# A change to a kernel

A Trainium2 kernel in Tile for eight cores. Each change is traced through the code before it is run; then its result is given, and at the end why.

## The inputs

From the reference program:

~~~python
D_MODEL = 1024
BATCH = 1
SEQ = 2048
DEPTH = 1
CHUNK = 64
QBLOCK = 128
EPS = 1e-6
NEG_INF = -1e30
DA_HEADS = 4
DA_QK_DIM = 64
DA_V_DIM = 128
DA_WIDTH = DA_HEADS * DA_V_DIM
GDN_HEADS = 4
GDN_K_DIM = 128
GDN_V_DIM = 128
GDN_WIDTH = GDN_HEADS * GDN_V_DIM
CONV_K = 4
GDN_CONV_DIM = 2 * GDN_HEADS * GDN_K_DIM + GDN_HEADS * GDN_V_DIM
N_BRANCH = 2
N_GROUPS = 4
EXPERTS_PER_GROUP = 8
N_EXPERTS = N_GROUPS * EXPERTS_PER_GROUP
TOP_K = 2
D_EXPERT = 512
MOE_BLOCK = 128
IN_SPLITS = [DA_HEADS * 2 * DA_QK_DIM, DA_HEADS * 2 * DA_QK_DIM, DA_HEADS * DA_V_DIM,
             GDN_HEADS * GDN_K_DIM, GDN_HEADS * GDN_K_DIM, GDN_HEADS * GDN_V_DIM, GDN_HEADS * GDN_V_DIM,
             GDN_HEADS, GDN_HEADS, N_BRANCH * D_MODEL]
D_IN = sum(IN_SPLITS)
kernel_name = 'hybrid_diffattn_gdn_hmoe_adaln'
~~~

The reference program's inputs, by name, type and shape, before any split over the cores:

~~~text
x: bfloat16 [1, 2048, 1024]
c: bfloat16 [1, 1024]
w_ada: bfloat16 [1, 1024, 6144]
b_ada: bfloat16 [1, 6144]
norm1_gain: bfloat16 [1, 1024]
w_in: bfloat16 [1, 1024, 5640]
da_q_norm: bfloat16 [1, 64]
da_k_norm: bfloat16 [1, 64]
da_lambda_q1: bfloat16 [1, 64]
da_lambda_k1: bfloat16 [1, 64]
da_lambda_q2: bfloat16 [1, 64]
da_lambda_k2: bfloat16 [1, 64]
da_out_norm: bfloat16 [1, 128]
gdn_conv: bfloat16 [1, 4, 1536]
gdn_a_log: bfloat16 [1, 4]
gdn_dt_bias: bfloat16 [1, 4]
gdn_out_norm: bfloat16 [1, 128]
w_branch_a: bfloat16 [1, 512, 1024]
w_branch_b: bfloat16 [1, 512, 1024]
w_out: bfloat16 [1, 1024, 1024]
norm2_gain: bfloat16 [1, 1024]
w_group: bfloat16 [1, 1024, 4]
b_group: bfloat16 [1, 4]
w_router: bfloat16 [1, 1024, 32]
b_router: bfloat16 [1, 32]
w1: bfloat16 [1, 32, 1024, 512]
w3: bfloat16 [1, 32, 1024, 512]
w2: bfloat16 [1, 32, 512, 1024]
~~~

## The kernel

This version passes the check below. Parts that the changes do not touch are left out, as marked.

~~~python
import math
import numpy as np
import ml_dtypes
import concourse.bass as bass
from concourse import mybir
from concourse.kernels.custom_comms import mesh
F = mybir.dt.float32
H = mybir.dt.float16
FR = mybir.dt.float32r
B = mybir.dt.bfloat16
I32 = mybir.dt.int32
U32 = mybir.dt.uint32
ACT = mybir.ActivationFunctionType
OP = mybir.AluOpType
AX = mybir.AxisListType
G8 = [list(range(8))]
EPS = 1e-6
def input_shard_spec():
    c8 = ("core_a", "core_b", "hbm")
    return {"w_ada": (None, None, c8), "b_ada": (None, c8)}
def _consts():
    i = np.arange(128)
# ... lines 23 to 40 left out
    m = np.zeros((8, 128, 256), np.float32)
    sl = np.zeros((8, 1, 4096), np.float32)
    kpos = (np.arange(8)[:, None, None] * 128 + np.arange(2)[None, :, None] * 1024 + np.arange(128)[None, None, :]).reshape(8, 256)
    for r in range(8):
        slope = 2.0 ** (-8.0 * (r // 2 + 1) / 4)
# ... lines 46 to 51 left out
        sl[r, 0] = row.reshape(-1)
# ... lines 53 to 62 left out
def kernel(tc, ins, outs):
    nc = tc.nc
    dbg = {o.name: o for o in outs[1:]}
    V, S, T, P = nc.vector, nc.scalar, nc.tensor, nc.gpsimd
    pid = nc.partition_id()
# ... lines 68 to 76 left out
    es = ExitStack()
    with es:
        pc = es.enter_context(tc.sbuf_pool(name="pc", bufs=1))
        ps = es.enter_context(tc.psum_pool(name="ps", bufs=1))
        def psum(shape, dt=F, tag="mm", name="pst"):
            return ps.tile(shape, dt, tag=tag, bufs={"mm": 4, "tp": 2, "at": 2}[tag], name=name)
        rows = pc.tile([96, 128], B, name="rows")
# ... lines 84 to 89 left out
        csb = pc.tile([128, 1280], B, name="csb")
        nc.sync.dma_start(csb[:], d_cb[:, :])
        wada = pm.tile([128, 8, 768], B, name="wada")
        wsrc = ins["w_ada"][0].rearrange("(k p) f -> p k f", p=128)
        for hh in range(2):
            nc.sync.dma_start(wada[:, hh * 4:hh * 4 + 4, :], wsrc[:, hh * 4:hh * 4 + 4, :])
        cst = pc.tile([128, 642], F, name="cst")
        nc.sync.dma_start(cst[:], d_cf[:, :])
        misc = pc.tile([128, 8], F, name="misc")
        nc.sync.dma_start(misc[:], d_misc[bass.ds(pid, 1), :, :].rearrange("o p f -> p (o f)"))
        xo = pc.tile([128, 2, 1024], B, name="xo")
        xh = pm.tile([8, 1024], B, name="xh")
# ... lines 102 to 113 left out
        identr = pc.tile([128, 128], FR, name="identr")
        V.tensor_copy(identr[:], identb)
        identh = pc.tile([128, 128], H, name="identh")
        V.tensor_copy(identh[:], identb)
        onesr = csb[:, 1024:1152]
        ones2r = pc.tile([128, 2], FR, name="ones2r")
        V.tensor_copy(ones2r[:], csb[:, 1024:1026])
        half2r = pc.tile([128, 2], FR, name="half2r")
        V.tensor_copy(half2r[:], cst[:, 640:642])
        negh = pc.tile([128, 1], F, name="negh")
        V.memset(negh[:], -0.5)
        def rsq(dst, src, eps):
            V.tensor_scalar(dst, src, eps, None, OP.add)
            P.tensor_tensor(dst, dst, negh[0:dst.shape[0], :].to_broadcast(list(dst.shape)), OP.pow)
        cols = pc.tile([128, 96], F, name="cols")
# ... lines 129 to 137 left out
        modc = pc.tile([128, 48], F, name="modc")
        th = pm.tile([128, 8], F, name="th")
        S.activation(th[:], cols[:, 0:8], ACT.Tanh, scale=0.5)
        sc = pm.tile([128, 8], F, name="sc")
        V.scalar_tensor_tensor(sc[:], th[:], 1.0, cols[:, 0:8], OP.add, OP.mult)
        V.tensor_scalar(sc[:], sc[:], 0.5, None, OP.mult)
        s2 = pm.tile([128, 8, 2], B, name="s2")
# ... lines 145 to 150 left out
        m6 = pm.tile([128, 6], F, name="m6")
        m12 = pm.tile([128, 12], F, name="m12")
# ... lines 153 to 156 left out
        m8 = pm.tile([128, 8, 6], F, name="m8")
        mesh.tile_mesh_allgather_device(tc, m8[:], m6[:], "R P F -> S P R F", replica_groups=G8)
        V.tensor_copy(modc[:], m8[:].rearrange("p r j -> p (r j)"))
        A1 = pc.tile([128, 8], F, name="A1")
        V.scalar_tensor_tensor(A1[:], modc[:, 8:16], 1.0, cols[:, 14:22], OP.add, OP.mult)
        V.tensor_scalar(A1[:], A1[:], 32.0, None, OP.mult)
        A2 = pc.tile([128, 8], F, name="A2")
        es_r = ExitStack()
        recv = es_r.enter_context(tc.sbuf_pool(name="recv", bufs=1))
        RA = recv.tile([97, 8, 512], FR, name="RA")
        RV = recv.tile([128, 8, 260], H, name="RV")
        RB = recv.tile([128, 8, 512], H, name="RB")
        RG = recv.tile([128, 8, 2], F, name="RG")
        zt = pc.tile([128, 2, 512], F, name="zt")
        gt = pc.tile([128, 2, 2048], H, name="gt")
        es_w = ExitStack()
        pw = es_w.enter_context(tc.sbuf_pool(name="pw", bufs=1))
        hT = pw.tile([128, 8, 2, 132], H, name="hT")
        def xnorm(dst, src, n):
            junk = pm.tile([128, 1024], F, tag="junk", bufs=1, name="junk")
            ss = pm.tile([128, 1], F, tag="ss", bufs=3, name="ss")
            S.activation(junk[0:n, :], src, ACT.Square, accum_out=ss[0:n, :])
            rsq(ss[0:n, :], ss[0:n, :], 1024 * EPS)
            S.activation(dst, src, ACT.Copy, scale=ss[0:n, 0:1])
        xn = pm.tile([128, 2, 1024], F, name="xn")
        xhn = pm.tile([8, 1024], F, name="xhn")
# ... lines 183 to 204 left out
        V.tensor_scalar(A2[:], A2[:], 32.0, None, OP.mult)
        es_m.close()
        pC = es.enter_context(tc.sbuf_pool(name="pC", bufs=1, side="right"))
        recvC = pC.tile([128, 8, 384], H, name="recvC")
        es_s = ExitStack()
        psnd = es_s.enter_context(tc.sbuf_pool(name="psnd", bufs=1, side="right"))
        def load_cols(c0, n=512):
            wf = pw.tile([128, 8, 512], B, tag="wf", bufs=6, name="wf")
            for hh in range(2):
                nc.sync.dma_start(wf[:, hh * 4:hh * 4 + 4, 0:n], w_in[hh * 512:(hh + 1) * 512, c0:c0 + n].rearrange("(k p) f -> p k f", p=128))
            return wf
        def tokmm(wf, n, t):
            pq = psum([128, 512], tag="mm")
            for k in range(8):
                T.matmul(pq[:, 0:n], hT[:, k, t, 4:132], wf[:, k, 0:n], start=(k == 0), stop=(k == 7))
            return pq
        sendB = psnd.tile([128, 8, 512], H, tag="send", name="sendB")
        sendG = psnd.tile([128, 8, 2], F, name="sendG")
        for sec in range(3):
            wf = load_cols(1536 + sec * 512)
            if sec < 2:
                psc = psum([128, 4, 2, 2], tag="tp")
                si4 = pw.tile([128, 4, 256], F, tag="si4", bufs=2, name="si4")
            for hd in range(4):
# ... lines 229 to 232 left out
                y = pw.tile([128, 2, 128], F, tag="y", bufs=2, name="y")
# ... lines 234 to 236 left out
                tt = pw.tile([128, 256], F, tag="tt", bufs=2, name="tt")
                yf = y[:].rearrange("p t f -> p (t f)")
                S.activation(tt[:], yf, ACT.Tanh, scale=0.5)
                if sec < 2:
                    V.scalar_tensor_tensor(si4[:, hd, :], tt[:], 1.0, yf, OP.add, OP.mult)
                    sq = pw.tile([128, 256], FR, tag="sq", bufs=2, name="sq")
# ... lines 243 to 245 left out
                else:
                    sv = pw.tile([128, 256], H, tag="sv", bufs=2, name="sv")
# ... lines 248 to 252 left out
            if sec < 2:
                rq = pw.tile([128, 8], F, tag="rq", bufs=2, name="rq")
                rsq(rq[:], psc[:, :, :, 0].rearrange("p h t -> p (h t)"), 4 * EPS)
                rqr = pw.tile([128, 8], FR, tag="rqr", bufs=2, name="rqr")
# ... lines 257 to 270 left out
        dta = pw.tile([128, 2, 4], B, name="dta")
        nc.sync.dma_start(dta[:, 0, :], ins["gdn_dt_bias"][0, :].partition_broadcast(128))
        nc.sync.dma_start(dta[:, 1, :], ins["gdn_a_log"][0, :].partition_broadcast(128))
        ea = pw.tile([128, 4], F, name="ea")
        S.activation(ea[:], dta[:, 1, :], ACT.Exp)
        bg = pw.tile([128, 2, 8], F, name="bg")
# ... lines 277 to 279 left out
        beta = pw.tile([128, 2, 4], F, name="beta")
        S.activation(beta[:], bg[:, :, 0:4], ACT.Tanh, scale=0.5)
        V.tensor_scalar(beta[:], beta[:], 0.5, 0.5, OP.mult, OP.add)
        zz = pw.tile([128, 2, 4], F, name="zz")
        for t in range(2):
            V.tensor_tensor(zz[:, t, :], bg[:, t, 4:8], dta[:, 0, :], OP.add)
        az = pw.tile([128, 2, 4], F, name="az")
# ... lines 287 to 297 left out
        sendV = psnd.tile([128, 8, 260], H, name="sendV")
# ... lines 299 to 309 left out
        sendQ = psnd.tile([64, 8, 512], FR, tag="send", name="sendQ")
        wqk = [load_cols(0), load_cols(512)]
        wfs = pw.tile([128, 8, 8, 2, 64], B, name="wfs")
        for qk in range(2):
            (V, P)[qk].tensor_copy(wfs[:, :, :, qk, :], wqk[qk][:].rearrange("p k (s d) -> p k s d", d=64))
        for g in range(2):
            raw4 = pw.tile([128, 4, 256], F, tag="si4", bufs=2, name="raw4")
            psc = psum([128, 4, 2, 2], tag="tp")
            for s in range(4):
# ... lines 319 to 323 left out
                sq = pw.tile([128, 256], FR, tag="sq", bufs=2, name="sq")
# ... lines 325 to 327 left out
            rq = pw.tile([128, 16], F, tag="rq", bufs=2, name="rq")
            rsq(rq[:], psc[:].rearrange("p s t e -> p (s t e)"), 64 * EPS)
            rqr = pw.tile([128, 16, 64], FR, tag="rqr2", bufs=1, name="rqr2")
# ... lines 331 to 343 left out
        for t in range(2):
            pq = tokmm(wf, 512, t)
            tt = pw.tile([128, 512], F, tag="tz", bufs=2, name="tz")
# ... lines 347 to 349 left out
        for c in range(4):
            wf = load_cols(3592 + c * 512)
            for t in range(2):
                pq = tokmm(wf, 512, t)
                tt = pw.tile([128, 512], F, tag="tz", bufs=2, name="tz")
                S.activation(tt[:], pq[:], ACT.Tanh, scale=0.5)
                V.tensor_scalar(gt[:, t, c * 512:(c + 1) * 512], tt[:], 0.5, 0.5, OP.mult, OP.add)
        es_w.close()
        nlam = pc.tile([128, 1], F, name="nlam")
        with tc.sbuf_pool(name="plam", bufs=1) as pl:
            lt = pl.tile([128, 4, 64], B, name="lt")
            for n, nm in enumerate(("da_lambda_q1", "da_lambda_k1", "da_lambda_q2", "da_lambda_k2")):
                nc.sync.dma_start(lt[:, n, :], ins[nm][0, :].partition_broadcast(128))
            pr = pl.tile([128, 2, 64], F, name="pr")
            V.tensor_tensor(pr[:], lt[:, 0::2, :], lt[:, 1::2, :], OP.mult)
            sm = pl.tile([128, 2], F, name="sm")
            V.tensor_reduce(sm[:], pr[:], AX.X, OP.add)
            ex = pl.tile([128, 2], F, name="ex")
# ... lines 368 to 378 left out
        sendC = psnd.tile([128, 8, 384], H, tag="send", name="sendC")
# ... lines 380 to 383 left out
        be, gg = RG[:, :, 0], RG[:, :, 1]
        gcl = pg.tile([128, 16], F, name="gcl")
        gc, gl = gcl[:, 0:8], gcl[:, 8:16]
        onesf = pg.tile([128, 128], F, name="onesf")
        V.memset(onesf[:], 1.0)
        gh = pg.tile([128, 2, 8], F, name="gh")
        for a in range(2):
            V.tensor_scalar(gh[:, a, :], gg, hm[a], None, OP.mult)
        ggc = pg.tile([128, 8], F, name="ggc")
# ... lines 393 to 397 left out
        egl = pg.tile([128, 2, 8], F, name="egl")
        V.tensor_copy(gcl[:], p1[:, 0:16])
        S.activation(egl[:].rearrange("p a t -> p (a t)"), p1[:, 16:32], ACT.Exp)
        ngc = pg.tile([128, 8], F, name="ngc")
        V.tensor_scalar(ngc[:], gc, -1.0, None, OP.mult)
        egc = pg.tile([128, 8], F, name="egc")
        S.activation(egc[:], gc, ACT.Exp)
        bex = pg.tile([128, 8], F, name="bex")
        V.tensor_tensor(bex[:], be, egc[:], OP.mult)
        kdx = pg.tile([128, 8], F, name="kdx")
        V.tensor_tensor(kdx[:], gl, gc, OP.subtract)
        S.activation(kdx[:], kdx[:], ACT.Exp)
        QD = pg.tile([128, 8, 128], FR, name="QD")
        KV = pg.tile([128, 8, 256], FR, name="KV")
        QK = pg.tile([128, 8, 128], FR, name="QK")
        kd = pg.tile([128, 8, 128], FR, name="kd")
        TT = pg.tile([128, 8, 128], FR, name="TT")
        es_g2 = ExitStack()
        pg2 = es_g2.enter_context(tc.sbuf_pool(name="pg2", bufs=1, side="right"))
        LT = pg2.tile([128, 8, 128], F, name="LT")
        Tm = pg2.tile([128, 8, 128], FR, name="Tm")
# ... lines 419 to 421 left out
        for t in range(8):
# ... lines 423 to 427 left out
            er = pg2.tile([128, 128], F, tag="er", bufs=2, name="er")
            S.activation(er[:], pgc[:, 0:128], ACT.Exp)
            DT = pg2.tile([128, 128], F, tag="DT", bufs=2, name="DT")
# ... lines 431 to 441 left out
        for n in range(6):
            for q4 in range(2):
                sl4 = slice(q4 * 4, q4 * 4 + 4)
                LM = pg2.tile([128, 4, 128], FR, tag="LM", bufs=2, name="LM")
# ... lines 446 to 449 left out
                X = pg2.tile([128, 4, 128], FR, tag="X", bufs=2, name="X")
# ... lines 451 to 462 left out
        uu = pg3.tile([128, 8, 128], FR, name="uu")
        uh = pg3.tile([128, 8, 2, 128], FR, name="uh")
        AT = pg3.tile([128, 16, 128], FR, name="AT")
        G = pg3.tile([128, 8, 128], FR, name="G")
        St = pg3.tile([128, 17, 256], FR, name="St")
        for t in range(8):
            pu = psum([128, 256], tag="mm")
            T.matmul(pu[:], TT[:, t, :], KV[:, t, :], start=True, stop=True)
            w2 = pg3.tile([128, 2, 128], FR, tag="w2", bufs=2, name="w2")
            wf_ = pg3.tile([128, 128], FR, tag="wf_", bufs=2, name="wf_")
# ... lines 473 to 491 left out
        SE = pg3.tile([128, 8, 128], F, name="SE")
# ... lines 493 to 503 left out
        Sin = pg3.tile([128, 128], FR, name="Sin")
# ... lines 505 to 511 left out
        with tc.sbuf_pool(name="pat", bufs=1) as pt_:
            am = pt_.tile([128, 256], B, name="am")
            nc.sync.dma_start(am[:], d_cm[bass.ds(pid, 1), :, :].rearrange("o p f -> p (o f)"))
            mx = pt_.tile([128, 16, 4], F, name="mx")
            nm = pt_.tile([128, 16], F, name="nm")
            V.memset(mx[:], -3e38)
            def grp(n, off, c, m):
                t, r0 = c // 2, (c % 2) * 4
                return RA[0:n, r0:r0 + m, off + t * 128:off + t * 128 + 128]
            for g in range(4):
# ... lines 522 to 534 left out
                nr = pt_.tile([4, 128], FR, tag="nr", bufs=2, name="nr")
                V.tensor_copy(nr[:], ptr[:])
                nc.sync.dma_start(grp(97, 0, g, 4)[96:97].bitcast(F), nr[:].bitcast(F))
                PT = []
                for kt in range(4 * g + 4):
# ... lines 540 to 545 left out
                    e = pt_.tile([128, 512], H, tag="PT%d" % (kt % 16), bufs=1, name="PT")
                    S.activation(e[:, d * 128:512], pq[:, d * 128:512], ACT.Exp)
                    PT.append(e)
                for rr_ in range(4):
# ... lines 550 to 553 left out
                    il = pt_.tile([128, 1], F, tag="il", bufs=3, name="il")
# ... lines 555 to 559 left out
        es_s.close()
        es_r.close()
        if "d_C" in dbg:
            nc.sync.dma_start(dbg["d_C"][:, :, :], recvC[:])
        if "stop2" in dbg:
            return
        d_y = nc.dram_tensor("d_y", [2048, 1024], B)
        zr = pc.tile([128, 1024], B, name="zr")
        V.memset(zr[:], 0.0)
        for hh in range(4):
            nc.sync.dma_start(d_y[hh * 512:(hh + 1) * 512, :].rearrange("(c p) f -> p c f", p=128), zr[:].unsqueeze(1).to_broadcast([128, 4, 1024]))
        rall = pc.tile([128, 8, 8], F, name="rall")
        gidx = pc.tile([128, 4], U32, name="gidx")
        px1 = es.enter_context(tc.sbuf_pool(name="px1", bufs=1))
        x1 = px1.tile([128, 2, 1024], F, name="x1")
        g2b = px1.tile([128, 1024], F, name="g2b")
        d_h = nc.dram_tensor("d_h", [256, 1024], B)
        d_hall = nc.dram_tensor("d_hall", [2048, 1024], B)
        d_yr = nc.dram_tensor("d_yr", [2048, 1024], B)
        d_o = nc.dram_tensor("d_o", [256, 1024], B)
        d_oall = nc.dram_tensor("d_oall", [2048, 1024], B)
        with tc.sbuf_pool(name="po", bufs=1) as po_:
            def loadw(ap, kk, name):
                wb = po_.tile([128, kk, 1024], B, name=name)
                nc.sync.dma_start(wb[:], ap.rearrange("(k p) f -> p k f", p=128))
                return wb
            wa = loadw(ins["w_branch_a"][0], 4, "wa")
            wbb = loadw(ins["w_branch_b"][0], 4, "wbb")
            wo = loadw(ins["w_out"][0], 8, "wo")
            g1b = po_.tile([128, 1024], F, name="g1b")
            for dst, c0 in ((g1b, 16), (g2b, 40)):
                for hh in range(2):
                    pb = psum([128, 512], tag="mm")
                    for k in range(4):
                        T.matmul(pb[:, k * 128:(k + 1) * 128], modc[:, c0 + hh * 4 + k:c0 + hh * 4 + k + 1].to_broadcast([128, 128]), ident, start=True, stop=True)
                    V.tensor_copy(dst[:, hh * 512:(hh + 1) * 512], pb[:])
            wr = po_.tile([128, 8, 36], B, name="wr")
            nc.scalar.dma_start(wr[:, :, 0:32], ins["w_router"][0].rearrange("(k p) f -> p k f", p=128))
            nc.scalar.dma_start(wr[:, :, 32:36], ins["w_group"][0].rearrange("(k p) f -> p k f", p=128))
            wrf = po_.tile([128, 8, 36], F, name="wrf")
            V.tensor_copy(wrf[:], wr[:])
            rb = po_.tile([128, 36], B, name="rb")
            nc.scalar.dma_start(rb[:, 0:32], ins["b_router"][0, :].partition_broadcast(128))
            nc.scalar.dma_start(rb[:, 32:36], ins["b_group"][0, :].partition_broadcast(128))
            oaT = po_.tile([128, 4, 256], H, name="oaT")
            obT = po_.tile([128, 4, 256], H, name="obT")
            rv = recvC[:].rearrange("p (h m) f -> p h m f", m=2)
            for t in range(2):
                oa = po_.tile([128, 4, 128], F, tag="oa", bufs=2, name="oa")
                V.scalar_tensor_tensor(oa[:], rv[:, :, 1, t * 128:t * 128 + 128], nlam[:, 0:1], rv[:, :, 0, t * 128:t * 128 + 128], OP.mult, OP.add)
                ob = po_.tile([128, 4, 128], F, tag="ob", bufs=2, name="ob")
                V.tensor_copy(ob[:], rv[:, :, t, 256:384])
                ss = po_.tile([128, 8], F, tag="ss8", bufs=2, name="ss8")
                sq = po_.tile([128, 8, 128], F, tag="sq8", bufs=1, name="sq8")
# ... lines 614 to 617 left out
                fin = po_.tile([128, 8], F, tag="fin", bufs=2, name="fin")
# ... lines 619 to 629 left out
            mT = po_.tile([128, 8, 256], H, name="mT")
            for t in range(2):
                mg = po_.tile([128, 1024], H, tag="mg", bufs=2, name="mg")
                for c in range(2):
# ... lines 634 to 639 left out
                    tmp = po_.tile([128, 512], F, tag="tmp", bufs=2, name="tmp")
# ... lines 641 to 648 left out
            h2T = po_.tile([128, 8, 256], F, name="h2T")
            xb = po_.tile([128, 2, 1024], B, name="xb")
            pay = po_.tile([128, 2, 4], F, name="pay")
            gxf = po_.tile([128, 4], F, name="gxf")
            for t in range(2):
# ... lines 654 to 660 left out
                junk = po_.tile([128, 1024], B, tag="junk2", bufs=2, name="junk2")
                ss = po_.tile([128, 1], F, tag="ssx", bufs=2, name="ssx")
                S.activation(junk[:], x1[:, t, :], ACT.Square, accum_out=ss[:])
                rsq(ss[:], ss[:], 1024 * EPS)
                xn2 = po_.tile([128, 1024], F, tag="xn2", bufs=1, name="xn2")
                S.activation(xn2[:], x1[:, t, :], ACT.Copy, scale=ss[:, 0:1])
                V.tensor_copy(xb[:, t, :], xn2[:])
                for hh in range(2):
                    pt = psum([128, 4, 128], tag="tp")
                    for k in range(4):
                        T.transpose(pt[:, k, :], xn2[:, (hh * 4 + k) * 128:(hh * 4 + k + 1) * 128], ident)
                    for k in range(4):
                        kk = hh * 4 + k
# ... lines 674 to 677 left out
                lg = po_.tile([128, 36], F, tag="lg", bufs=2, name="lg")
                V.tensor_tensor(lg[:], pl_[:], rb[:], OP.add)
                sm = po_.tile([128, 12], F, tag="rsm", bufs=2, name="rsm")
# ... lines 681 to 687 left out
                v8 = po_.tile([128, 8], F, tag="v8", bufs=2, name="v8")
                i8 = po_.tile([128, 8], U32, tag="i8", bufs=2, name="i8")
# ... lines 690 to 698 left out
                e7 = po_.tile([128, 2], U32, tag="e7", bufs=2, name="e7")
# ... lines 700 to 702 left out
            pidx = po_.tile([128, 1], F, name="pidx")
            V.tensor_copy(pidx[:], csb[:, 1168:1169])
            V.tensor_scalar(gxf[:], gxf[:], pidx[:, 0:1], None, OP.add)
            V.tensor_copy(gidx[:], gxf[:])
            nc.sync.dma_start(d_h[:, :].rearrange("(t p) f -> p t f", p=128), xb[:])
            mesh.tile_mesh_allgather_device(tc, rall[:], pay[:].rearrange("p t f -> p (t f)"), "R P F -> S P R F", replica_groups=G8)
            mesh.tile_mesh_allgather_device(tc, d_hall[:, :], d_h[:, :], replica_groups=G8)
        if "d_x1" in dbg:
            nc.sync.dma_start(dbg["d_x1"][:, :, :], x1[:])
            nc.sync.dma_start(dbg["d_rall"][:, :, :], rall[:])
        if "stop3" in dbg:
            return
        NB = 8
        with tc.sbuf_pool(name="pe", bufs=1) as pe:
            w1 = pe.tile([128, 32, 512], B, name="w1")
            w3 = pe.tile([128, 32, 512], B, name="w3")
            w2 = pe.tile([128, 16, 1024], B, name="w2")
            for j in range(4):
                nc.sync.dma_start(w1[:, j * 8:(j + 1) * 8, :], ins["w1"][0, bass.ds(pid + 8 * j, 1), :, :].rearrange("o (k p) f -> p (o k) f", p=128))
                nc.scalar.dma_start(w3[:, j * 8:(j + 1) * 8, :], ins["w3"][0, bass.ds(pid + 8 * j, 1), :, :].rearrange("o (k p) f -> p (o k) f", p=128))
                nc.sync.dma_start(w2[:, j * 4:(j + 1) * 4, :], ins["w2"][0, bass.ds(pid + 8 * j, 1), :, :].rearrange("o (k p) f -> p (o k) f", p=128))
            rl = rall[:].rearrange("p r (t f) -> p (r t) f", f=4)
            M4 = pe.tile([128, 4, 16], F, name="M4")
            tmpm = pe.tile([128, 16], F, name="tmpm")
            wt = pe.tile([128, 16], F, name="wt")
            V.memset(wt[:], 0.0)
            for j in range(4):
# ... lines 730 to 732 left out
                for msk, wcol in ((M4[:, j, :], 2), (tmpm[:], 3)):
                    tw = pe.tile([128, 16], F, tag="tw", bufs=2, name="tw")
# ... lines 735 to 737 left out
            onesf = pe.tile([128, 128], F, name="onesf2")
# ... lines 739 to 743 left out
            tot = pe.tile([128, 64], F, name="tot")
            V.tensor_copy(tot[:], pp[:, 64:128])
            d0 = pe.tile([128, 4, 16], F, name="d0")
            V.memset(d0[:], 1.0)
            V.memset(d0[:, :, 0:1], 0.0)
            inc = pe.tile([128, 4, 16], F, name="inc")
            V.tensor_tensor_scan(inc[:].rearrange("p j t -> p (j t)"), d0[:].rearrange("p j t -> p (j t)"), tot[:], 0.0, OP.mult, OP.add)
            nblk = pe.tile([128, 4], F, name="nblk")
            cmpt = pe.tile([128, 4, 16], F, name="cmpt")
            thr = pe.tile([128, 16], F, name="thr")
# ... lines 754 to 756 left out
            bend = pe.tile([128, 4], F, name="bend")
            one4 = pe.tile([128, 4], F, name="one4")
            V.memset(one4[:], 1.0)
            V.tensor_tensor_scan(bend[:], one4[:], nblk[:], 0.0, OP.mult, OP.add)
            bst = pe.tile([128, 4], F, name="bst")
            V.tensor_tensor(bst[:], bend[:], nblk[:], OP.subtract)
            V.tensor_scalar(bst[:], bst[:], 128.0, None, OP.mult)
            pos = pe.tile([128, 4, 16], F, name="pos")
# ... lines 765 to 769 left out
            gs = pe.tile([128, 16], F, name="gs")
            V.tensor_reduce(gs[:], pos[:].rearrange("p j t -> p t j"), AX.X, OP.add)
            V.tensor_scalar(gs[:], gs[:], -1.0, None, OP.add)
            bex_ = pe.tile([128, 20, 4], F, name="bex_")
            V.tensor_tensor(bex_[:], cst[:, 512:532].unsqueeze(2).to_broadcast([128, 20, 4]), bend[:].unsqueeze(1).to_broadcast([128, 20, 4]), OP.is_ge)
            be_ = pe.tile([128, 24], F, name="be_")
            V.tensor_reduce(be_[:, 0:20], bex_[:], AX.X, OP.add)
            V.tensor_scalar(be_[:, 0:20], be_[:, 0:20], 3.0, None, OP.min)
            V.tensor_scalar(be_[:, 20:21], bend[:, 3:4], float(-NB), 0.0, OP.add, OP.max)
            bei = pe.tile([128, 24], I32, name="bei")
            V.tensor_copy(bei[:, 0:21], be_[:, 0:21])
            vals = pe.tile([128, 16, 5], B, name="vals")
            V.tensor_copy(vals[:, :, 0], csb[:, 1152:1168])
            V.tensor_copy(vals[:, :, 1], csb[:, 1168:1169].to_broadcast([128, 16]))
            V.tensor_copy(vals[:, :, 2], wt[:])
            V.tensor_tensor(vals[:, :, 3], wt[:], vals[:, :, 2], OP.subtract)
            V.memset(vals[:, :, 4], 1.0)
            iob = pe.tile([128, 128], B, name="iob")
            V.tensor_copy(iob[:], cst[:, 512:640])
            def block(b, dyn=None):
                sh = pe.tile([128, 16], B, tag="sh", bufs=2, name="sh")
                if dyn is None:
                    V.tensor_scalar(sh[:], gs[:], float(-128 * b), None, OP.add)
                    ev = nc.values_load(bei[0:1, b:b + 1], engines=[mybir.EngineType.PE], min_val=0, max_val=3, skip_runtime_bounds_check_because="clamped to 0..3 above")
                else:
                    V.tensor_tensor(sh[:], gs[:], dyn[0].to_broadcast([128, 16]), OP.add)
                    ev = dyn[1]
                OH = pe.tile([128, 16, 128], B, tag="OH", bufs=2, name="OH")
                V.tensor_tensor(OH[:], iob[:].unsqueeze(1).to_broadcast([128, 16, 128]), sh[:].unsqueeze(2).to_broadcast([128, 16, 128]), OP.is_equal)
                pv = psum([128, 8], tag="tp")
                for t in range(16):
                    T.matmul(pv[:, 0:5], OH[:, t, :], vals[:, t, :], start=(t == 0), stop=(t == 15))
                sl = pe.tile([128, 8], F, tag="sl", bufs=3, name="sl")
                V.tensor_copy(sl[:, 0:5], pv[:, 0:5])
                V.tensor_scalar(sl[:, 5:6], sl[:, 0:1], 128.0, sl[:, 1:2], OP.mult, OP.add)
                V.tensor_scalar(sl[:, 6:7], sl[:, 4:5], -4096.0, 4096.0, OP.mult, OP.add)
                V.tensor_tensor(sl[:, 6:7], sl[:, 6:7], sl[:, 5:6], OP.add)
                V.tensor_tensor(sl[:, 7:8], sl[:, 2:3], sl[:, 3:4], OP.add)
                si = pe.tile([128, 2], U32, tag="si", bufs=3, name="si")
                V.tensor_copy(si[:], sl[:, 5:7])
                xg = pe.tile([128, 1024], B, tag="xg", bufs=2, name="xg")
                P.indirect_dma_start(out=xg[:], out_offset=None, in_=d_hall[:, :], in_offset=bass.IndirectOffsetOnAxis(ap=si[:, 0:1], axis=0))
                xT = pe.tile([128, 8, 128], B, tag="xT", bufs=2, name="xT")
                pt = psum([128, 8, 128], B, tag="tp")
                for k in range(8):
                    T.transpose(pt[:, k, :], xg[:, k * 128:(k + 1) * 128], identb)
                for k in range(8):
                    if k % 2:
                        V.tensor_scalar(xT[:, k, :], pt[:, k, :], A2[:, k:k + 1], modc[:, 24 + k:25 + k], OP.mult, OP.add)
                    else:
                        S.activation(xT[:, k, :], pt[:, k, :], ACT.Identity, scale=A2[:, k:k + 1], bias=modc[:, 24 + k:25 + k])
                p1 = psum([128, 512], tag="mm")
                p3 = psum([128, 512], tag="mm")
                for k in range(8):
                    T.matmul(p1[:], xT[:, k, :], w1[:, bass.ds(ev * 8 + k, 1), :].rearrange("p o f -> p (o f)"), start=(k == 0), stop=(k == 7))
                    T.matmul(p3[:], xT[:, k, :], w3[:, bass.ds(ev * 8 + k, 1), :].rearrange("p o f -> p (o f)"), start=(k == 0), stop=(k == 7))
                th = pe.tile([128, 512], F, tag="th", bufs=2, name="th")
                S.activation(th[:], p1[:], ACT.Silu)
                hid = pe.tile([128, 512], B, tag="hid", bufs=2, name="hid")
                V.tensor_tensor(hid[:], th[:], p3[:], OP.mult)
                pt2 = psum([128, 4, 128], B, tag="tp")
                for k in range(4):
                    T.transpose(pt2[:, k, :], hid[:, k * 128:(k + 1) * 128], identb)
                hT2 = pe.tile([128, 4, 128], B, tag="hT2", bufs=2, name="hT2")
                V.tensor_copy(hT2[:], pt2[:])
                yo = pe.tile([128, 1024], B, tag="yo", bufs=2, name="yo")
                for c in range(2):
                    py = psum([128, 512], tag="mm")
                    for k in range(4):
                        T.matmul(py[:], hT2[:, k, :], w2[:, bass.ds(ev * 4 + k, 1), c * 512:(c + 1) * 512].rearrange("p o f -> p (o f)"), start=(k == 0), stop=(k == 3))
                    S.activation(yo[:, c * 512:(c + 1) * 512], py[:], ACT.Copy, scale=sl[:, 7:8])
                P.indirect_dma_start(out=d_y[:, :], out_offset=bass.IndirectOffsetOnAxis(ap=si[:, 1:2], axis=0), in_=yo[:], in_offset=None, bounds_check=2047, oob_is_err=False)
            for b in range(NB):
                block(b)
            nx = nc.values_load(bei[0:1, 20:21], min_val=0, max_val=19 - NB, skip_runtime_bounds_check_because="at most 19 blocks hold 2048 slots of 4 experts")
            boff = pe.tile([128, 1], F, name="boff")
            V.memset(boff[:], float(-128 * NB))
            with tc.For_i(0, nx, 1) as iv:
                ev = nc.values_load(bei[0:1, bass.ds(iv + NB, 1)], engines=[mybir.EngineType.PE], min_val=0, max_val=3, skip_runtime_bounds_check_because="clamped to 0..3 above")
                block(None, (boff[:, 0:1], ev))
                V.tensor_scalar(boff[:], boff[:], -128.0, None, OP.add)
            mesh.tile_mesh_alltoall_device(tc, d_yr[:, :].rearrange("(s p j) f -> p s (j f)", s=8, p=128), d_y[:, :].rearrange("(s p j) f -> p s (j f)", s=8, p=128), "R P S F -> S P R F", replica_groups=G8)
        with tc.sbuf_pool(name="pf", bufs=1) as pf:
            ob_ = pf.tile([128, 2, 1024], B, name="ob_")
            for t in range(2):
                ya = pf.tile([128, 1024], B, tag="ya", bufs=2, name="ya")
                yb = pf.tile([128, 1024], B, tag="yb", bufs=2, name="yb")
                for n, yy in ((0, ya), (1, yb)):
                    P.indirect_dma_start(out=yy[:], out_offset=None, in_=d_yr[:, :], in_offset=bass.IndirectOffsetOnAxis(ap=gidx[:, 2 * t + n:2 * t + n + 1], axis=0))
                ys = pf.tile([128, 1024], F, tag="ys", bufs=2, name="ys")
                V.tensor_tensor(ys[:], ya[:], yb[:], OP.add)
                V.tensor_tensor(ys[:], ys[:], g2b[:], OP.mult)
                V.tensor_tensor(ob_[:, t, :], ys[:], x1[:, t, :], OP.add)
            nc.sync.dma_start(d_o[:, :].rearrange("(t p) f -> p t f", p=128), ob_[:])
            mesh.tile_mesh_allgather_device(tc, d_oall[:, :], d_o[:, :], replica_groups=G8)
            for t in range(2):
                nc.sync.dma_start(outs[0][0][t * 1024:(t + 1) * 1024, :].rearrange("(r p) f -> r (p f)", r=8), d_oall[:, :].rearrange("(r t p) f -> t r (p f)", r=8, t=2)[t])
~~~

## The check

Each version is built for the chip and then run in the instruction-level simulator with its race detector on. The run must end, and the outputs must be finite and agree with the reference within bounds. A version can fail by a data race, a semaphore race, a deadlock, NaN or inf, wrong values, a read of memory that it has not written, or a refusal by the build. The simulator fills memory that was never written with NaN and refuses most reads of bytes that still belong to an earlier tile. Tile gives a tile its slot at its first write; tiles of one tag take their slots in the order in which the code first writes them, while other ready work may be reordered; a deadlock over slots is found when the kernel is built.

## Change 1, to the kernel above

~~~diff
--- before.py
+++ after.py
@@ -38,6 +38,7 @@
     b[:, 1024:1152] = 1.0
     b[:, 1152:1168] = i[None, :16]
     b[:, 1168] = i
+    b[:, 1169:1185] = (np.arange(16) % 2) * 8 + np.arange(16) // 2
     m = np.zeros((8, 128, 256), np.float32)
     sl = np.zeros((8, 1, 4096), np.float32)
     kpos = (np.arange(8)[:, None, None] * 128 + np.arange(2)[None, :, None] * 1024 + np.arange(128)[None, None, :]).reshape(8, 256)
@@ -204,8 +205,12 @@
         V.scalar_tensor_tensor(A2[:], modc[:, 32:40], 1.0, cols[:, 22:30], OP.add, OP.mult)
         V.tensor_scalar(A2[:], A2[:], 32.0, None, OP.mult)
         es_m.close()
-        pC = es.enter_context(tc.sbuf_pool(name="pC", bufs=1, side="right"))
+        es_o = ExitStack()
+        pC = es_o.enter_context(tc.sbuf_pool(name="pC", bufs=1, side="right"))
         recvC = pC.tile([128, 8, 384], H, name="recvC")
+        wa = pC.tile([128, 4, 1024], B, name="wa")
+        wbb = pC.tile([128, 4, 1024], B, name="wbb")
+        wo = pC.tile([128, 8, 1024], B, name="wo")
         es_s = ExitStack()
         psnd = es_s.enter_context(tc.sbuf_pool(name="psnd", bufs=1, side="right"))
         def load_cols(c0, n=512):
@@ -355,6 +360,15 @@
                 S.activation(tt[:], pq[:], ACT.Tanh, scale=0.5)
                 V.tensor_scalar(gt[:, t, c * 512:(c + 1) * 512], tt[:], 0.5, 0.5, OP.mult, OP.add)
         es_w.close()
+        for wt_, nm_, kk in ((wa, "w_branch_a", 4), (wbb, "w_branch_b", 4), (wo, "w_out", 8)):
+            nc.sync.dma_start(wt_[:], ins[nm_][0].rearrange("(k p) f -> p k f", p=128))
+        d_y = [nc.dram_tensor("d_y%d" % c, [2048, 512], B) for c in range(2)]
+        d_yr = [nc.dram_tensor("d_yr%d" % c, [2048, 512], B) for c in range(2)]
+        zr = pc.tile([128, 512], B, name="zr")
+        V.memset(zr[:], 0.0)
+        for c in range(2):
+            for hh in range(2):
+                nc.sync.dma_start(d_y[c][hh * 1024:(hh + 1) * 1024, :].rearrange("(c p) f -> p c f", p=128), zr[:].unsqueeze(1).to_broadcast([128, 8, 512]))
         nlam = pc.tile([128, 1], F, name="nlam")
         with tc.sbuf_pool(name="plam", bufs=1) as pl:
             lt = pl.tile([128, 4, 64], B, name="lt")
@@ -563,29 +577,24 @@
             nc.sync.dma_start(dbg["d_C"][:, :, :], recvC[:])
         if "stop2" in dbg:
             return
-        d_y = nc.dram_tensor("d_y", [2048, 1024], B)
-        zr = pc.tile([128, 1024], B, name="zr")
-        V.memset(zr[:], 0.0)
-        for hh in range(4):
-            nc.sync.dma_start(d_y[hh * 512:(hh + 1) * 512, :].rearrange("(c p) f -> p c f", p=128), zr[:].unsqueeze(1).to_broadcast([128, 4, 1024]))
         rall = pc.tile([128, 8, 8], F, name="rall")
         gidx = pc.tile([128, 4], U32, name="gidx")
         px1 = es.enter_context(tc.sbuf_pool(name="px1", bufs=1))
         x1 = px1.tile([128, 2, 1024], F, name="x1")
         g2b = px1.tile([128, 1024], F, name="g2b")
-        d_h = nc.dram_tensor("d_h", [256, 1024], B)
+        d_h = [nc.dram_tensor("d_h%d" % t, [128, 1024], B) for t in range(2)]
         d_hall = nc.dram_tensor("d_hall", [2048, 1024], B)
-        d_yr = nc.dram_tensor("d_yr", [2048, 1024], B)
-        d_o = nc.dram_tensor("d_o", [256, 1024], B)
-        d_oall = nc.dram_tensor("d_oall", [2048, 1024], B)
-        with tc.sbuf_pool(name="po", bufs=1) as po_:
-            def loadw(ap, kk, name):
-                wb = po_.tile([128, kk, 1024], B, name=name)
-                nc.sync.dma_start(wb[:], ap.rearrange("(k p) f -> p k f", p=128))
-                return wb
-            wa = loadw(ins["w_branch_a"][0], 4, "wa")
-            wbb = loadw(ins["w_branch_b"][0], 4, "wbb")
-            wo = loadw(ins["w_out"][0], 8, "wo")
+        d_o = [nc.dram_tensor("d_o%d" % c, [256, 512], B) for c in range(2)]
+        d_oall = [nc.dram_tensor("d_oall%d" % c, [2048, 512], B) for c in range(2)]
+        pwm = es.enter_context(tc.sbuf_pool(name="pwm", bufs=1))
+        gate_ = pwm.tile([128, 2], H, name="gate_")
+        nc.sync.dma_start(gate_[:, 0:2], recvC[:, 7, 382:384])
+        w1 = pwm.tile([128, 32, 512], B, name="w1")
+        w3 = pwm.tile([128, 32, 512], B, name="w3")
+        for j in range(4):
+            nc.sync.dma_start(w1[:, j * 8:(j + 1) * 8, :], ins["w1"][0, bass.ds(pid + 8 * j, 1), :, :].rearrange("o (k p) f -> p (o k) f", p=128))
+            nc.sync.dma_start(w3[:, j * 8:(j + 1) * 8, :], ins["w3"][0, bass.ds(pid + 8 * j, 1), :, :].rearrange("o (k p) f -> p (o k) f", p=128))
+        with tc.sbuf_pool(name="po", bufs=1, side="right") as po_:
             g1b = po_.tile([128, 1024], F, name="g1b")
             for dst, c0 in ((g1b, 16), (g2b, 40)):
                 for hh in range(2):
@@ -665,6 +674,8 @@
                 xn2 = po_.tile([128, 1024], F, tag="xn2", bufs=1, name="xn2")
                 S.activation(xn2[:], x1[:, t, :], ACT.Copy, scale=ss[:, 0:1])
                 V.tensor_copy(xb[:, t, :], xn2[:])
+                nc.sync.dma_start(d_h[t][:, :], xb[:, t, :])
+                mesh.tile_mesh_allgather_device(tc, d_hall[t * 1024:(t + 1) * 1024, :], d_h[t][:, :], replica_groups=G8)
                 for hh in range(2):
                     pt = psum([128, 4, 128], tag="tp")
                     for k in range(4):
@@ -704,22 +715,19 @@
             V.tensor_copy(pidx[:], csb[:, 1168:1169])
             V.tensor_scalar(gxf[:], gxf[:], pidx[:, 0:1], None, OP.add)
             V.tensor_copy(gidx[:], gxf[:])
-            nc.sync.dma_start(d_h[:, :].rearrange("(t p) f -> p t f", p=128), xb[:])
             mesh.tile_mesh_allgather_device(tc, rall[:], pay[:].rearrange("p t f -> p (t f)"), "R P F -> S P R F", replica_groups=G8)
-            mesh.tile_mesh_allgather_device(tc, d_hall[:, :], d_h[:, :], replica_groups=G8)
+        es_o.close()
         if "d_x1" in dbg:
             nc.sync.dma_start(dbg["d_x1"][:, :, :], x1[:])
             nc.sync.dma_start(dbg["d_rall"][:, :, :], rall[:])
         if "stop3" in dbg:
             return
         NB = 8
-        with tc.sbuf_pool(name="pe", bufs=1) as pe:
-            w1 = pe.tile([128, 32, 512], B, name="w1")
-            w3 = pe.tile([128, 32, 512], B, name="w3")
+        with tc.sbuf_pool(name="pe", bufs=1, side="right") as pe:
             w2 = pe.tile([128, 16, 1024], B, name="w2")
+            gate2 = pe.tile([1, 2], B, name="gate2")
+            nc.sync.dma_start(gate2[:], d_hall[2047:2048, 1022:1024])
             for j in range(4):
-                nc.sync.dma_start(w1[:, j * 8:(j + 1) * 8, :], ins["w1"][0, bass.ds(pid + 8 * j, 1), :, :].rearrange("o (k p) f -> p (o k) f", p=128))
-                nc.scalar.dma_start(w3[:, j * 8:(j + 1) * 8, :], ins["w3"][0, bass.ds(pid + 8 * j, 1), :, :].rearrange("o (k p) f -> p (o k) f", p=128))
                 nc.sync.dma_start(w2[:, j * 4:(j + 1) * 4, :], ins["w2"][0, bass.ds(pid + 8 * j, 1), :, :].rearrange("o (k p) f -> p (o k) f", p=128))
             rl = rall[:].rearrange("p r (t f) -> p (r t) f", f=4)
             M4 = pe.tile([128, 4, 16], F, name="M4")
@@ -778,37 +786,43 @@
             V.tensor_scalar(be_[:, 20:21], bend[:, 3:4], float(-NB), 0.0, OP.add, OP.max)
             bei = pe.tile([128, 24], I32, name="bei")
             V.tensor_copy(bei[:, 0:21], be_[:, 0:21])
-            vals = pe.tile([128, 16, 5], B, name="vals")
+            vals = pe.tile([128, 16, 6], B, name="vals")
             V.tensor_copy(vals[:, :, 0], csb[:, 1152:1168])
-            V.tensor_copy(vals[:, :, 1], csb[:, 1168:1169].to_broadcast([128, 16]))
-            V.tensor_copy(vals[:, :, 2], wt[:])
-            V.tensor_tensor(vals[:, :, 3], wt[:], vals[:, :, 2], OP.subtract)
-            V.memset(vals[:, :, 4], 1.0)
-            iob = pe.tile([128, 128], B, name="iob")
-            V.tensor_copy(iob[:], cst[:, 512:640])
-            def block(b, dyn=None):
-                sh = pe.tile([128, 16], B, tag="sh", bufs=2, name="sh")
-                if dyn is None:
-                    V.tensor_scalar(sh[:], gs[:], float(-128 * b), None, OP.add)
-                    ev = nc.values_load(bei[0:1, b:b + 1], engines=[mybir.EngineType.PE], min_val=0, max_val=3, skip_runtime_bounds_check_because="clamped to 0..3 above")
-                else:
-                    V.tensor_tensor(sh[:], gs[:], dyn[0].to_broadcast([128, 16]), OP.add)
-                    ev = dyn[1]
-                OH = pe.tile([128, 16, 128], B, tag="OH", bufs=2, name="OH")
-                V.tensor_tensor(OH[:], iob[:].unsqueeze(1).to_broadcast([128, 16, 128]), sh[:].unsqueeze(2).to_broadcast([128, 16, 128]), OP.is_equal)
-                pv = psum([128, 8], tag="tp")
-                for t in range(16):
-                    T.matmul(pv[:, 0:5], OH[:, t, :], vals[:, t, :], start=(t == 0), stop=(t == 15))
-                sl = pe.tile([128, 8], F, tag="sl", bufs=3, name="sl")
-                V.tensor_copy(sl[:, 0:5], pv[:, 0:5])
-                V.tensor_scalar(sl[:, 5:6], sl[:, 0:1], 128.0, sl[:, 1:2], OP.mult, OP.add)
-                V.tensor_scalar(sl[:, 6:7], sl[:, 4:5], -4096.0, 4096.0, OP.mult, OP.add)
-                V.tensor_tensor(sl[:, 6:7], sl[:, 6:7], sl[:, 5:6], OP.add)
-                V.tensor_tensor(sl[:, 7:8], sl[:, 2:3], sl[:, 3:4], OP.add)
-                si = pe.tile([128, 2], U32, tag="si", bufs=3, name="si")
-                V.tensor_copy(si[:], sl[:, 5:7])
-                xg = pe.tile([128, 1024], B, tag="xg", bufs=2, name="xg")
-                P.indirect_dma_start(out=xg[:], out_offset=None, in_=d_hall[:, :], in_offset=bass.IndirectOffsetOnAxis(ap=si[:, 0:1], axis=0))
+            V.tensor_copy(vals[:, :, 1], csb[:, 1169:1185])
+            V.tensor_copy(vals[:, :, 2], csb[:, 1168:1169].to_broadcast([128, 16]))
+            V.tensor_copy(vals[:, :, 3], wt[:])
+            V.tensor_tensor(vals[:, :, 4], wt[:], vals[:, :, 3], OP.subtract)
+            V.memset(vals[:, :, 5], 1.0)
+            gi_ = pe.tile([128, 3, 16], I32, name="gi_")
+            V.tensor_copy(gi_[:, 0, :], gs[:])
+            V.tensor_single_scalar(gi_[:, 1, :], gi_[:, 0, :], 127, OP.bitwise_and)
+            V.tensor_single_scalar(gi_[:, 2, :], gi_[:, 0, :], 7, OP.arith_shift_right)
+            sb_ = pe.tile([128, 2, 16], F, name="sb_")
+            V.tensor_copy(sb_[:], gi_[:, 1:3, :])
+            bq = pe.tile([128, 16, 20], B, name="bq")
+            V.tensor_tensor(bq[:], cst[:, 512:532].unsqueeze(1).to_broadcast([128, 16, 20]), sb_[:, 1, :].unsqueeze(2).to_broadcast([128, 16, 20]), OP.is_equal)
+            vb = pe.tile([128, 16, 20, 6], B, name="vb")
+            P.tensor_tensor(vb[:], bq[:].unsqueeze(3).to_broadcast([128, 16, 20, 6]), vals[:].unsqueeze(2).to_broadcast([128, 16, 20, 6]), OP.mult)
+            OH = pe.tile([128, 16, 128], B, name="OH")
+            V.tensor_tensor(OH[:], cst[:, 512:640].unsqueeze(1).to_broadcast([128, 16, 128]), sb_[:, 0, :].unsqueeze(2).to_broadcast([128, 16, 128]), OP.is_equal)
+            pv = psum([128, 120], tag="tp")
+            for t in range(16):
+                T.matmul(pv[:], OH[:, t, :], vb[:, t, :, :].rearrange("p b v -> p (b v)"), start=(t == 0), stop=(t == 15))
+            sl = pe.tile([128, 20, 6], F, name="sl")
+            V.tensor_copy(sl[:], pv[:].rearrange("p (b v) -> p b v", v=6))
+            fx = pe.tile([128, 4, 20], F, name="fx")
+            V.scalar_tensor_tensor(fx[:, 0, :], sl[:, :, 1], 128.0, sl[:, :, 2], OP.mult, OP.add)
+            V.scalar_tensor_tensor(fx[:, 1, :], sl[:, :, 0], 128.0, sl[:, :, 2], OP.mult, OP.add)
+            V.tensor_scalar(fx[:, 3, :], sl[:, :, 5], -4096.0, 4096.0, OP.mult, OP.add)
+            V.tensor_tensor(fx[:, 1, :], fx[:, 1, :], fx[:, 3, :], OP.add)
+            V.tensor_tensor(fx[:, 2, :], sl[:, :, 3], sl[:, :, 4], OP.add)
+            ix = pe.tile([128, 2, 20], U32, name="ix")
+            V.tensor_copy(ix[:], fx[:, 0:2, :])
+            def gather(gcol, tag="xg", bufs=NB):
+                xg = pe.tile([128, 1024], B, tag=tag, bufs=bufs, name="xg")
+                P.indirect_dma_start(out=xg[:], out_offset=None, in_=d_hall[:, :], in_offset=bass.IndirectOffsetOnAxis(ap=gcol, axis=0))
+                return xg
+            def up(xg, ev):
                 xT = pe.tile([128, 8, 128], B, tag="xT", bufs=2, name="xT")
                 pt = psum([128, 8, 128], B, tag="tp")
                 for k in range(8):
@@ -822,45 +836,63 @@
                 p3 = psum([128, 512], tag="mm")
                 for k in range(8):
                     T.matmul(p1[:], xT[:, k, :], w1[:, bass.ds(ev * 8 + k, 1), :].rearrange("p o f -> p (o f)"), start=(k == 0), stop=(k == 7))
+                for k in range(8):
                     T.matmul(p3[:], xT[:, k, :], w3[:, bass.ds(ev * 8 + k, 1), :].rearrange("p o f -> p (o f)"), start=(k == 0), stop=(k == 7))
                 th = pe.tile([128, 512], F, tag="th", bufs=2, name="th")
                 S.activation(th[:], p1[:], ACT.Silu)
                 hid = pe.tile([128, 512], B, tag="hid", bufs=2, name="hid")
                 V.tensor_tensor(hid[:], th[:], p3[:], OP.mult)
+                return hid
+            def turn(hid, tag="hT2", bufs=NB):
                 pt2 = psum([128, 4, 128], B, tag="tp")
                 for k in range(4):
                     T.transpose(pt2[:, k, :], hid[:, k * 128:(k + 1) * 128], identb)
-                hT2 = pe.tile([128, 4, 128], B, tag="hT2", bufs=2, name="hT2")
+                hT2 = pe.tile([128, 4, 128], B, tag=tag, bufs=bufs, name="hT2")
                 V.tensor_copy(hT2[:], pt2[:])
-                yo = pe.tile([128, 1024], B, tag="yo", bufs=2, name="yo")
+                return hT2
+            def down(hT2, ev, c, wcol, scol):
+                py = psum([128, 512], tag="at")
+                for k in range(4):
+                    T.matmul(py[:], hT2[:, k, :], w2[:, bass.ds(ev * 4 + k, 1), c * 512:(c + 1) * 512].rearrange("p o f -> p (o f)"), start=(k == 0), stop=(k == 3))
+                yo = pe.tile([128, 512], B, tag="yo", bufs=6, name="yo")
+                S.activation(yo[:], py[:], ACT.Copy, scale=wcol)
+                P.indirect_dma_start(out=d_y[c][:, :], out_offset=bass.IndirectOffsetOnAxis(ap=scol, axis=0), in_=yo[:], in_offset=None, bounds_check=2047, oob_is_err=False)
+            load_ev = lambda col: nc.values_load(col, engines=[mybir.EngineType.PE], min_val=0, max_val=3, skip_runtime_bounds_check_because="clamped to 0..3 above")
+            xgs = [gather(ix[:, 0, b:b + 1]) for b in range(NB)]
+            evs, hTs, prev = [], [], None
+            for b in range(NB):
+                evs.append(load_ev(bei[0:1, b:b + 1]))
+                hid = up(xgs[b], evs[b])
+                if prev is not None:
+                    hTs.append(turn(prev))
+                prev = hid
+            hTs.append(turn(prev))
+            nx = nc.values_load(bei[0:1, 20:21], min_val=0, max_val=19 - NB, skip_runtime_bounds_check_because="at most 19 blocks hold 2048 slots of 4 experts")
+            with tc.For_i(0, nx, 1) as iv:
+                ev = load_ev(bei[0:1, bass.ds(iv + NB, 1)])
+                ixd = pe.tile([128, 2], U32, tag="ixd", bufs=2, name="ixd")
+                V.tensor_copy(ixd[:].unsqueeze(2), ix[:, :, bass.ds(iv + NB, 1)])
+                fxd = pe.tile([128, 1], F, tag="fxd", bufs=2, name="fxd")
+                V.tensor_copy(fxd[:], fx[:, 2, bass.ds(iv + NB, 1)])
+                hTd = turn(up(gather(ixd[:, 0:1], "xgd", 1), ev), "hT2d", 1)
                 for c in range(2):
-                    py = psum([128, 512], tag="mm")
-                    for k in range(4):
-                        T.matmul(py[:], hT2[:, k, :], w2[:, bass.ds(ev * 4 + k, 1), c * 512:(c + 1) * 512].rearrange("p o f -> p (o f)"), start=(k == 0), stop=(k == 3))
-                    S.activation(yo[:, c * 512:(c + 1) * 512], py[:], ACT.Copy, scale=sl[:, 7:8])
-                P.indirect_dma_start(out=d_y[:, :], out_offset=bass.IndirectOffsetOnAxis(ap=si[:, 1:2], axis=0), in_=yo[:], in_offset=None, bounds_check=2047, oob_is_err=False)
-            for b in range(NB):
-                block(b)
-            nx = nc.values_load(bei[0:1, 20:21], min_val=0, max_val=19 - NB, skip_runtime_bounds_check_because="at most 19 blocks hold 2048 slots of 4 experts")
-            boff = pe.tile([128, 1], F, name="boff")
-            V.memset(boff[:], float(-128 * NB))
-            with tc.For_i(0, nx, 1) as iv:
-                ev = nc.values_load(bei[0:1, bass.ds(iv + NB, 1)], engines=[mybir.EngineType.PE], min_val=0, max_val=3, skip_runtime_bounds_check_because="clamped to 0..3 above")
-                block(None, (boff[:, 0:1], ev))
-                V.tensor_scalar(boff[:], boff[:], -128.0, None, OP.add)
-            mesh.tile_mesh_alltoall_device(tc, d_yr[:, :].rearrange("(s p j) f -> p s (j f)", s=8, p=128), d_y[:, :].rearrange("(s p j) f -> p s (j f)", s=8, p=128), "R P S F -> S P R F", replica_groups=G8)
-        with tc.sbuf_pool(name="pf", bufs=1) as pf:
-            ob_ = pf.tile([128, 2, 1024], B, name="ob_")
-            for t in range(2):
-                ya = pf.tile([128, 1024], B, tag="ya", bufs=2, name="ya")
-                yb = pf.tile([128, 1024], B, tag="yb", bufs=2, name="yb")
-                for n, yy in ((0, ya), (1, yb)):
-                    P.indirect_dma_start(out=yy[:], out_offset=None, in_=d_yr[:, :], in_offset=bass.IndirectOffsetOnAxis(ap=gidx[:, 2 * t + n:2 * t + n + 1], axis=0))
-                ys = pf.tile([128, 1024], F, tag="ys", bufs=2, name="ys")
-                V.tensor_tensor(ys[:], ya[:], yb[:], OP.add)
-                V.tensor_tensor(ys[:], ys[:], g2b[:], OP.mult)
-                V.tensor_tensor(ob_[:, t, :], ys[:], x1[:, t, :], OP.add)
-            nc.sync.dma_start(d_o[:, :].rearrange("(t p) f -> p t f", p=128), ob_[:])
-            mesh.tile_mesh_allgather_device(tc, d_oall[:, :], d_o[:, :], replica_groups=G8)
-            for t in range(2):
-                nc.sync.dma_start(outs[0][0][t * 1024:(t + 1) * 1024, :].rearrange("(r p) f -> r (p f)", r=8), d_oall[:, :].rearrange("(r t p) f -> t r (p f)", r=8, t=2)[t])
+                    down(hTd, ev, c, fxd[:, 0:1], ixd[:, 1:2])
+            for c in range(2):
+                for b in range(NB):
+                    down(hTs[b], evs[b], c, fx[:, 2, b:b + 1], ix[:, 1, b:b + 1])
+                mesh.tile_mesh_alltoall_device(tc, d_yr[c][:, :].rearrange("(s p j) f -> p s (j f)", s=8, p=128), d_y[c][:, :].rearrange("(s p j) f -> p s (j f)", s=8, p=128), "R P S F -> S P R F", replica_groups=G8)
+                for t in range(2):
+                    ya = pe.tile([128, 512], B, tag="ya", bufs=2, name="ya")
+                    yb = pe.tile([128, 512], B, tag="yb", bufs=2, name="yb")
+                    for n, yy in ((0, ya), (1, yb)):
+                        P.indirect_dma_start(out=yy[:], out_offset=None, in_=d_yr[c][:, :], in_offset=bass.IndirectOffsetOnAxis(ap=gidx[:, 2 * t + n:2 * t + n + 1], axis=0))
+                    ys = pe.tile([128, 512], F, tag="ys", bufs=2, name="ys")
+                    cs = slice(c * 512, (c + 1) * 512)
+                    V.tensor_tensor(ys[:], ya[:], yb[:], OP.add)
+                    V.tensor_tensor(ys[:], ys[:], g2b[:, cs], OP.mult)
+                    ob_ = pe.tile([128, 512], B, tag="ob_", bufs=2, name="ob_")
+                    V.tensor_tensor(ob_[:], ys[:], x1[:, t, cs], OP.add)
+                    nc.sync.dma_start(d_o[c][t * 128:(t + 1) * 128, :], ob_[:])
+                mesh.tile_mesh_allgather_device(tc, d_oall[c][:, :], d_o[c][:, :], replica_groups=G8)
+                for t in range(2):
+                    nc.sync.dma_start(outs[0][0][t * 1024:(t + 1) * 1024, c * 512:(c + 1) * 512].rearrange("(r p) f -> r p f", r=8), d_oall[c][:, :].rearrange("(r t p) f -> t r p f", r=8, t=2)[t])
~~~

### Trace

1. Diff, in order.
 - `b[:, 1169:1185]`: 16 new constant columns of `csb`.
 - `pC` moves to `es_o` and gains `wa`, `wbb`, `wo`.
 - After `es_w.close()`: loads of those three, `d_y`/`d_yr` split into two 512-column tensors, `zr` halved, zero fills moved up.
 - `d_h`, `d_o`, `d_oall` become lists; a left pool `pwm` holds `gate_`, `w1`, `w3`; `po` goes to the right side.
 - `d_hall` is gathered in two halves inside the `t` loop; `es_o.close()` follows.
 - `pe` goes right, with `gate2`, and `w2` loaded behind it.
 - Slot tables for all 20 blocks come from one matmul chain (`vb`, `OH`, `pv`, `sl`, `fx`, `ix`).
 - `block` splits into `gather`, `up`, `turn`, `down`; `py` uses PSUM tag `at`; the loop indexes `fx` and `ix` dynamically.
 - All-to-all, combine, all-gather and output are done per column half inside `pe`.

2. Constants. `(np.arange(16) % 2) * 8 + np.arange(16) // 2` gives 0, 8, 1, 9, ... 15, exact in bf16. The tile is `csb = pc.tile([128, 1280], B`, so column 1184 exists. Lines of _consts are partly left out; the new write comes after every one printed for `b`. The printed reads of `csb` at 1024:1152, 1152:1168 and 1168 keep their data.

3. Pool nesting on the right: `pC`, then `psnd` above it, closed by `es_s.close()`; then `po` above `pC`, ended by its `with`; then `es_o.close()`, then `pe`. This is last in, first out. On the left, `es_r.close()` precedes `px1` and `pwm`. The early returns skip `es_o.close()`, but only for debug outputs.

4. Space while `pw` is open, in bytes per partition.
 - `pc`: 256+2560+2568+32+4096+512+256+20+384+192+64+4096+8192, plus `zr` 1024 and later small tiles 276: about 24,530.
 - `recv`: 16384+4160+8192+64 = 28,800.
 - `pw`: hT 4224, wf 49152, si4 8192, y/tt/sq 6144, sv 1024, wfs 16384, rqr2 4096, tz 4096, small about 400: about 93,700.
 - `pC`: 6144+8192+8192+16384 = 38,912.
 - `psnd`: 16384+64+4160 = 20,608.
 - The sum is about 206,550 against about 212,992, the 208 KiB that the Trainium skill's page on SBUF leaves after the descriptor scratch. About 6,400 bytes remain for padding.

5. Space later. GDN phase: 112,850 for `pc`, `recv`, `pC`, `psnd`, then `pg` about 26,000 and `pg3` 49,664; even with `pg2` (about 18,500) still open that is about 207,000. In the `po` phase: 24,530 + 12,288 + 65,568 + 38,912 + about 53,000 = about 194,000. In the `pe` phase: left side 102,400; `pe` has w2 32,768, tables about 13,000, xg 16,384, hT2 8,192, yo 6,144, xgd 2,048, hT2d 1,024, xT/th/hid 10,240, ya/yb/ys/ob_ 10,240, about 100,000. That makes about 202,500, which fits.

6. New names before first read. `wa`, `wbb`, `wo` are filled by `nc.sync.dma_start(wt_[:], ins[nm_][0]...)` with the old rearrange, before the left-out merge lines read them. `zr` is memset before its DMA; two fills of 1024 rows cover 2048 rows of each `d_y[c]`. `gate_` reads `recvC[:, 7, 382:384]`, received data with shape [128, 2] and dtype H on both sides. `gate2` reads row 2047, inside the second half of `d_hall`, after its all-gather. Neither gate waits for something later in the code: `recvC` comes from attention, `d_hall` from collectives already written above it.

7. Row order of `d_hall`. Half t gathers [128, 1024] from each core r, so token (r, t, p) sits at t*1024 + r*128 + p. The router column is c = 2r + t from `"p r (t f) -> p (r t) f"`. For r=3, t=1: c=7, the constant is 8+3 = 11, and 11*128 = 1408 = 1024+384. The first column gives 0, the last (c=15) gives 15, row 1920. The gather index `fx[:, 0, :]` uses value 1 times 128 plus value 2, the permuted index. The scatter index `fx[:, 1, :]` uses value 0, the original order, as `d_y` and `gidx` expect.

8. Slot tables. Does an unassigned token, with `gs` = -1, leak into block 0? -1 & 127 = 127 and -1 >> 7 arithmetically is -1. `bq` compares -1 with 0..19 and is zero, so its `vb` row is zero although `OH` has a one at slot 127. A token at gs = 260 gets block 2, slot 4. Each used slot has one token, so the sum over 16 `t` is that token's values; hi/lo weights and integers up to 127 are bf16 values multiplied by 0 or 1. An empty slot gets gather row 0, scatter row 4096 and weight 0; `bounds_check=2047, oob_is_err=False` drops the write.

9. Operand legality. `P.tensor_tensor(vb...)` reads SBUF only, with three free dims 16, 20, 6, and GpSimd touches no PSUM. The bitwise operations run on I32 tiles; the Trainium skill's page on DVE scalar operands says raw-bit mode is exact for AND and passes an immediate as a raw pattern. `pv` is [128, 120] fp32, 480 bytes, one bank; the moving operand is 120 bf16 columns. All VectorE inputs start at partition 0.

10. PSUM slots: `mm` 4, `tp` 2, `at` 2, eight banks. `up` takes one `tp` and two `mm`; `turn` takes one `tp`; `down` takes one `at`. Splitting the interleaved p1/p3 chains leaves each group in its own bank with its own start.

11. SBUF slots. `xg` has 8 buffers for 8 gathers. `hid` has 2: trip b=0 writes hid0 with no turn; b=1 writes hid1 then turns hid0; b=2 reuses hid0's slot, already read. The last turn handles hid7. `hT2` has 8 slots and 8 holders, read after the loop; the loop writes only `hT2d` and `xgd`, so the held tiles survive. `yo` has 6, each freed by its scatter. No tile waits on a later one.

12. Dynamic loop. With nx up to 11, iv + NB runs from 8 to at most 18 (bound 19), inside the 20 columns of `ix` and `fx`. `ixd[:].unsqueeze(2)` is [128, 2, 1], matching `ix[:, :, bass.ds(iv + NB, 1)]`. `nx` is loaded with no engine list, so the induction value is not confined to PE. Is holding `evs[0..7]` across the loop too many registers? Eight PE values plus the loop values stay live; the Trainium skill does not say how many registers an engine has. This stays a modest risk.

13. Scatter and exchange. Loop scatters and the 16 post-loop ones write distinct tokens; empties are dropped. `d_y[c]` viewed as (s p j) has 8*128*2 = 2048 rows, and the all-to-all of half c follows its eight `down` calls in code order through the same tensor. Each combine reads `d_yr[c]` through the unchanged `gidx`, then `d_o[c]` rows t*128 to t*128+127 fill both halves before the all-gather. The output row is t*1024 + r*128 + p from `d_oall` row r*256 + t*128 + p, the old mapping; columns 0:512 and 512:1024 are covered once.

14. Collective order is the same on every core: h half 0, h half 1, `rall`, then two all-to-alls and two gathers, none within the loop whose count differs by core. The two `d_hall` halves are disjoint destinations.

15. Weighing. No fault follows from the printed lines. The tightest points are the 6,400-byte margin of step 4 and the registers of step 12. The riskiest new access is the gather from the reordered `d_hall`, closed by `vals[:, :, 1]` taking `csb[:, 1169:1185]`. A pass is the forecast.

Verdict before the run: it passes the check (chance of passing: 75 in 100).

### Result

The version passed the check.

## Why change 1 passed

A near version deadlocked:

~~~text
concourse.bass_interp.DeadlockException: Deadlock detected!
Tile hT2_3450 (needed by I-3382, BassTileLoopBlock from kernel.py::871) is waiting for a slot of tag 'hT2' (without tag= or offset=, a tile's tag is its name) of pool 'pe' (bufs=8); all of that tag's slots are held by hT2_3066, hT2_3116, hT2_3166, hT2_3216, hT2_3266, hT2_3316, hT2_3366, hT2_3373.
If the tiles on a line above must be live at the same time, raise bufs= for their tag or give some of them another tag.
Core 0, ins I-3473, InstMatmult from kernel.py::856 deadlocked waiting for instruction I-3463, InstMatmult from kernel.py::856 to start in instruction I-3473
[cut]
~~~

From that version to this one:

~~~diff
--- before.py
+++ after.py
@@ -819,6 +819,6 @@
             ix = pe.tile([128, 2, 20], U32, name="ix")
             V.tensor_copy(ix[:], fx[:, 0:2, :])
-            def gather(gcol):
-                xg = pe.tile([128, 1024], B, tag="xg", bufs=NB, name="xg")
+            def gather(gcol, tag="xg", bufs=NB):
+                xg = pe.tile([128, 1024], B, tag=tag, bufs=bufs, name="xg")
                 P.indirect_dma_start(out=xg[:], out_offset=None, in_=d_hall[:, :], in_offset=bass.IndirectOffsetOnAxis(ap=gcol, axis=0))
                 return xg
@@ -844,9 +844,9 @@
                 V.tensor_tensor(hid[:], th[:], p3[:], OP.mult)
                 return hid
-            def turn(hid):
+            def turn(hid, tag="hT2", bufs=NB):
                 pt2 = psum([128, 4, 128], B, tag="tp")
                 for k in range(4):
                     T.transpose(pt2[:, k, :], hid[:, k * 128:(k + 1) * 128], identb)
-                hT2 = pe.tile([128, 4, 128], B, tag="hT2", bufs=NB, name="hT2")
+                hT2 = pe.tile([128, 4, 128], B, tag=tag, bufs=bufs, name="hT2")
                 V.tensor_copy(hT2[:], pt2[:])
                 return hT2
@@ -875,5 +875,5 @@
                 fxd = pe.tile([128, 1], F, tag="fxd", bufs=2, name="fxd")
                 V.tensor_copy(fxd[:], fx[:, 2, bass.ds(iv + NB, 1)])
-                hTd = turn(up(gather(ixd[:, 0:1]), ev))
+                hTd = turn(up(gather(ixd[:, 0:1], "xgd", 1), ev), "hT2d", 1)
                 for c in range(2):
                     down(hTd, ev, c, fxd[:, 0:1], ixd[:, 1:2])
~~~

The riskiest place is `hTs`. `up` and `turn` run for all eight blocks before `tc.For_i`, while `down(hTs[b], evs[b], c, ...)` reads the eight results only after it, in both column halves. Eight `hT2` tiles are therefore live across the loop, and `bufs=NB` is exactly eight.

The call `turn(up(gather(ixd[:, 0:1], "xgd", 1), ev), "hT2d", 1)` keeps this right: the loop's own tile takes a slot of another tag, and `down` inside the same trip consumes it.

The near version called `turn` without a tag, so the loop's tile was a ninth `hT2`. The message names it: `hT2_3450`, needed by the `BassTileLoopBlock` I-3382, waits on tag `hT2` (bufs=8), whose slots eight tiles hold. Their last readers follow the loop and the loop needs a slot, a cycle found at build, so no program results. The rule comes from the message: tiles live at the same time need more bufs or another tag. In the kernel before the change, `hT2` with `bufs=2` was safe because `block` read each tile in the same call.

On a chip. No chip run of this version is shown, and a pass in the simulator leaves that open.

The trace in hindsight. The forecast was right. Step 11 decided it: eight slots, eight holders "read after the loop", and `hT2d` for the loop.

Step 11's "the loop writes only `hT2d` and `xgd`" is false: it also writes `ixd`, `fxd`, `xT`, `th`, `hid` and `yo`.

Step 3's "The early returns skip `es_o.close()`" is false for `stop3`: its `return` stands after that call, so of the two printed returns only `stop2` skips it.

Step 5 is false in "about 53,000" for `po`: its larger printed tiles alone make 55,048 bytes (thirteen 4,096-byte units, plus 576, 1,152 and 72). The phase total is then about 196,300, not "about 194,000"; it still fits.

The pass settles, for build and simulator, the 6,400-byte margin of step 4 and the eight held PE values of step 12. Step 5 had to assume where the GDN pools close, since those lines are left out.

To carry over. When a change splits a loop body so that results are kept in a list and read after a following loop, count the tiles of each tag still live there, and check that the loop's own tiles of that tag have a slot beyond them or another tag.
